# A change to a kernel

A Trainium2 kernel in raw Bass. Each change is traced through the code before it is run; then its result is given, and at the end why.

## The inputs

From the reference program:

~~~python
D_MODEL = 1024
BATCH = 1
SEQ = 512
DEPTH = 2
DEEPNORM_ALPHA = (2 * DEPTH) ** 0.25
DEEPNORM_BETA = (8 * DEPTH) ** -0.25
LN_EPS = 1e-5
CONV_CH = D_MODEL
CONV_WIDTH = 31
SSM_INNER = D_MODEL
SSM_HEAD_DIM = 64
SSM_HEADS = SSM_INNER // SSM_HEAD_DIM
SSM_GROUPS = 2
SSM_HPG = SSM_HEADS // SSM_GROUPS
SSM_STATE = 128
SSM_CONV = 4
SSM_CHUNK = 128
SSM_XBC = SSM_INNER + 2 * SSM_GROUPS * SSM_STATE
EVEN_IN = 2 * CONV_CH + SSM_INNER + SSM_XBC + SSM_HEADS
EVEN_MIX = CONV_CH + SSM_INNER
GLA_HEADS = 4
GLA_DK_TOTAL = D_MODEL // 2
GLA_DV_TOTAL = D_MODEL
GLA_DK = GLA_DK_TOTAL // GLA_HEADS
GLA_DV = GLA_DV_TOTAL // GLA_HEADS
GLA_RANK = 16
GLA_TAU = 16.0
GLA_CHUNK = 64
ODD_IN = 2 * GLA_DK_TOTAL + 2 * GLA_DV_TOTAL + GLA_RANK
MEM_LEN = 256
XA_HEADS = 4
XA_HEAD_DIM = D_MODEL // XA_HEADS
D_FF = 4 * D_MODEL
N_EVEN = (DEPTH + 1) // 2
N_ODD = DEPTH // 2
DEPTH_2 = 1
HEAD_DIM = 64
BLOCK = 128
RMS_EPS = 1e-6
SUBLN_EPS = 1e-5
A_HEADS = 4
B_HEADS = 8
B_KV_HEADS = 2
def setup_inputs(seed=0):
    out = dict(first_inputs(seed))
    for name, value in second_inputs(seed + 1).items():
        if name != "x":
            out[name + "_2"] = value
    return out
def setup_inputs(seed=0):
    import zlib
    import numpy as np
    out = dict(_drawn_inputs(seed))
    spreads = {}
    factors = {'even_conv_b': 8.0,
     'even_conv_ln_g': 8.0,
     'even_conv_ln_b': 8.0,
     'even_ssm_conv_b': 8.0,
     'even_d_skip': 8.0,
     'even_ssm_norm_g': 8.0,
     'odd_b_gate': 5.228,
     'odd_head_norm_g': 8.0,
     'b_forget_2': 8.0,
     'lambda_q1_2': 8.0,
     'lambda_k1_2': 6.87,
     'lambda_q2_2': 5.862,
     'lambda_k2_2': 4.373,
     'subln_gain_2': 4.721,
     'sinks_2': 6.835}
    for name, (base, spread) in spreads.items():
        noise = np.random.default_rng([zlib.crc32(name.encode()), seed]).standard_normal(out[name].shape)
        drawn = base * np.exp(spread * noise) if base else spread * noise
        out[name] = __import__('jax').numpy.asarray(drawn.astype(out[name].dtype))
    for name, factor in factors.items():
        out[name] = (out[name] * factor).astype(out[name].dtype)
    return out
~~~

## The kernel

This version passes the check below. Parts that the changes do not touch are left out, as marked.

~~~python
from contextlib import ExitStack
import concourse.bass as bass
from concourse import mybir
F32 = mybir.dt.float32
F32R = mybir.dt.float32r
ALU = mybir.AluOpType
ACT = mybir.ActivationFunctionType
AX = mybir.AxisListType
P = 128
T = 512
TT = T // P
D = 1024
KC = D // P
PANEL = 256
# ... lines 15 to 32 left out
P1, P2, P5, P7, P6, P4, P3 = PRODUCTS = ("a11 b11", "a12 b21", "s1 t1", "s3 t3", "s2 t2", "a22 t4", "s4 b22")
LOADED_QUARTER = {P1: (0, 0), P2: (512, 0), P5: (0, 0), P7: (0, 512), P3: (512, 512)}
SUMMED_WEIGHT = {P5: 0, P7: 1, P6: 2, P4: 3}
QUARTERED = 3
MLP_PANELS = 4 + len(PRODUCTS)
def weight_plan():
# ... lines 39 to 56 left out
    def mlp(i):
        for q in range(4):
            add(f"mlp{i}", f"mlp_w1{i}", 0, range(q * D, (q + 1) * D, PANEL), FM)
            if q < QUARTERED:
                for kind in PRODUCTS:
# ... lines 62 to 77 left out
    mlp(1)
    base = dict(a=0, b=2048, c=3328, gm=5384)
    for n, b in enumerate("abc"):
        if b == "b":
            add("qk_b", "w_in_2q", 0, [base["b"], base["b"] + PANEL], FM)
            add("kv_b", "w_in_2", 0, [base["b"] + 512], "kv")
            rows("g_b", "w_in_2", 0, base["b"] + 768, 1)
        else:
            if b == "a":
                rows("v_a", "w_in_2", 0, base[b] + D, 1)
            add(f"qk_{b}", "w_in_2", 0, range(base[b], base[b] + D, PANEL), FM)
            if b == "c":
                rows("v_c", "w_in_2", 0, base[b] + D, 1)
            g = base[b] + D + 512 + (8 if b == "c" else 0)
            rows(f"g_{b}", "w_in_2", 0, g, 1)
        g = base["gm"] + n * D
        add(f"gm_{b}", "w_in_2", 0, range(g, g + D, PANEL), FM)
        add(f"up_{b}", f"w_up_{b}_2", 0, [0, 512], UP)
    rows("w_o", "w_o_2", 0)
    return plan
PLAN = weight_plan()
NPANEL = len(PLAN)
FIRST_PANEL = {}
for _n, _p in enumerate(PLAN):
    FIRST_PANEL.setdefault(_p[0], _n)
CHUNKS = {FM: 2, TM: 2, FM_MEM: 2, TM_MEM: 1, UP: 4, "kv": 2, RMA: 0, RMB: 4,
          P1: 0, P2: 2, P5: 2, P7: 2, P6: 0, P4: 2, P3: 2}
DVE_BLOCKS = 6
CONV_STEPS = DVE_BLOCKS // 2 * (CONV_W - 1)
SHIFTS = 4
SHIFT_W = T + 28
CHUNK0, _c = [], 0
for _n, _p in enumerate(PLAN):
    if _n == FIRST_PANEL["z"] + 2:
        CONV_CHUNK = _c
        _c += KC - DVE_BLOCKS
    CHUNK0.append(_c)
    _c += CHUNKS[_p[4]]
ROW_PIECES, _r = [], 0
for _n, _p in enumerate(PLAN):
    ROW_PIECES.append(_r)
    _r += {RMA: 2, RMB: 1, P1: 2, P2: 1, P5: 1, P7: 1, P6: 2, P4: 1, P3: 1}.get(_p[4], 0)
    if _p[4] in (P1, P6):
        _q = sum(1 for p in PLAN[:_n + 1] if p[4] == P1) % QUARTERED
        _r -= _q == 0
RAW_B12, RAW_B22, RAW_T1 = RAW_SLOTS, RAW_SLOTS + 1, RAW_SLOTS + 2
RAW_AT, LOADS, _ring = [], [], 0
for _n, _p in enumerate(PLAN):
    if _p[4] in (P7, P3):
        RAW_AT.append(RAW_B12 if _p[4] == P7 else RAW_B22)
    elif _p[4] == P5:
        RAW_AT.append(RAW_T1)
    elif _p[4] in (P6, P4):
        RAW_AT.append(RAW_AT[_n - 4])
    else:
        RAW_AT.append(_ring % RAW_SLOTS)
        _ring += 1
    if _p[4] in (P5, P7, P3):
        _early = LOADS.index(_n - PRODUCTS.index(_p[4]) - 3)
        LOADS.insert(_early + 1 + (P5, P7, P3).index(_p[4]), _n)
    elif _p[3] is not None:
        LOADS.append(_n)
def free_at(n):
    kind = PLAN[n][4]
    if kind == P1:
        return 2 * (n + PRODUCTS.index(P4)) + 1
    if kind == P2:
        return 2 * (n - 1 + PRODUCTS.index(P4) + 1)
    if kind == P7:
        return 2 * (n - 3 + PRODUCTS.index(P6)) + 1
    return 2 * (n + 1)
def quarter_unit(n):
    return sum(1 for p in PLAN[:n + 1] if p[4] == P1) - 1
def unit_panel(i, q):
    return FIRST_PANEL[f"mlp{i}"] + MLP_PANELS * q + 4
def stage_chunk(name):
    return CHUNK0[FIRST_PANEL[name]]
AHEAD = dict(a=2, b=2, c=1)
def aux_plan():
    e = [("x", t, i) for t in range(TT) for i in range(2)] + [("par", i) for i in range(4)] + [("shift",)] + [("dt_rows",), ("dt",)]
    e += [("mem", j) for j in range(4)]
    def tile(c):
        return [("bc", c, q) for q in range(4)] + [("cb", c), ("xs", c, 0), ("xs", c, 1), ("bt", c)]
    e += [("acs",)] + tile(0)
    for c in range(TT):
        for g in range(2):
            e += [("yd", c, g)] + ([("yo", c, g)] if c else [])
        if c + 1 < TT:
            e += [("st", c, g) for g in range(2)] + tile(c + 1)
        e += [("yt", c, g) for g in range(2)]
    e += [("ln", "conv", i) for i in range(2)]
    def ln(name):
        return [("turn", name, k) for k in range(KC)]
    def attention(i):
        name = "x" + str(i)
        def pair(kind, hd):
            return [(name, kind, hd, j) for j in range(2)]
        def out(hd):
            return [("xpv", i, 2 * hd + j) for j in range(2)]
        return (pair("S", 0) + pair("S", 1) + pair("T", 0) + pair("T", 1) + out(0) + pair("S", 2) + out(1)
                + pair("T", 2) + pair("S", 3) + out(2) + pair("T", 3) + out(3))
    def units(name, us, ns, nt, pv=False):
        us = list(us)
        ahead = AHEAD.get(name.lower(), 1)
        out = [(name, "S", u, j) for u in us[:ahead] for j in range(ns)]
        for n, u in enumerate(us):
            turns = [(name, "T", u, j) for j in range(nt)]
            scores = [(name, "S", us[n + ahead], j) for j in range(ns)] if n + ahead < len(us) else []
            out += turns + scores if ahead == 2 else scores + turns
            if pv:
                out += [(name, "PV", u)]
            if name == "C" and u[1] < 2 and u[0] + 1 < 4:
                out += [("cb_c", 2 * u[0] + 2 + u[1])]
        return out
    def held(i):
        return [("held", i, j) for j in range(4)]
    e += ln("m0") + attention(0) + ln("a0") + held(0) + ln("f0")
    e += [("glow",), ("gate", 0), ("kend", 0)]
    for hd in range(GH):
        e += [("gate", hd + 1)] if hd + 1 < GH else []
        for t in range(TT):
            e += [("gatt", hd, t), ("gkv", hd, t, 0)] + ([("gkv", hd, t, 1)] if t + 1 < TT else [])
            e += [("go", hd, t - 1)] if t else [("gt", hd - 1, j) for j in range(2)] if hd else []
        e += [("kend", hd + 1)] if hd + 1 < GH else []
        e += [("go", hd, TT - 1)]
    e += [("gt", GH - 1, j) for j in range(2)]
    e += ln("m1") + attention(1) + ln("a1") + held(1)
    e += [("turn", "rms", t, i) for t in range(TT) for i in range(2)]
    e += units("A", [(hd, t) for hd in range(4) for t in range(TT)], 2, 1, True) + [("At", j) for j in range(4)]
    e += units("B", [(hd, t) for hd in range(4) for t in range(TT)], 2, 1, True) + [("Bt", j) for j in range(4)]
    e += [("fc_rows",), ("fc",), ("cc",), ("cb_c", 0), ("cb_c", 1)]
    e += units("C", [(pr, t) for pr in range(4) for t in range(TT)], 2, 2, True) + [("Ct", j) for j in range(4)]
    return e
AUX_PLAN = aux_plan()
AUX = {key: n for n, key in enumerate(AUX_PLAN)}
# ... lines 213 to 231 left out
def stage_end_chunk(name):
    last = max(n for n, p in enumerate(PLAN) if p[0] == name)
    return CHUNK0[last] + CHUNKS[PLAN[last][4]]
# ... lines 235 to 245 left out
def build(nc, w, out):
    with ExitStack() as ctx:
# ... lines 248 to 251 left out
            sems[name] = ctx.enter_context(nc.semaphore(name))
            return sems[name]
        raw = sb("raw", [P, RAW_SLOTS, KC, PANEL])
        w_hi = sb("w_hi", [P, W_SLOTS, KC, P], F32R)
        w_lo = sb("w_lo", [P, W_SLOTS, KC, P], F32R)
        def shared(name, shape, dt, at):
            return nc.alloc_sbuf_tensor_at(name, shape, dt, offset=at)
        x_at = nc.sbuf_base
        x_hi = sb("x_hi", [P, KC, T], F32R)
        x_lo = sb("x_lo", [P, KC, T], F32R)
        y_hi = sb("y_hi", [P, KC, T], F32R)
        y_lo = sb("y_lo", [P, KC, T], F32R)
        assert nc.sbuf_base == x_at + 4 * 4 * KC * T
        x_plain = shared("x_plain", [P, 2, KC, T], F32, x_at)
        y_plain = shared("y_plain", [P, KC * T], F32, x_at + 3 * 4 * KC * T)
        h = sb("h", [P, TT, D])
        WN = 18432
        work_at = nc.sbuf_base
        work = sb("work", [P, WN])
        assert nc.sbuf_base == work_at + 4 * WN
        memo = shared("memo", [P, 2 * KC * MEM], F32R, work_at + 4 * 10240)
        hidden_lo = shared("hidden_lo", [P, KC, T], F32R, work_at + 4 * 6144)
        s3_lo = shared("s3_lo", [P, 4, PANEL], F32R, work_at + 4 * 1024)
        par = sb("par", [P, sum(PAR_ROWS)])
        ident = sb("ident", [P, P])
        triu = sb("triu", [P, P])
        ones = sb("ones", [P, P])
        w_small = sb("w_small", [P, KC, 16])
        ws_both = sb("ws_both", [P, KC, 32], F32R)
        fold16 = sb("fold16", [32, 16])
        fold8 = sb("fold8", [16, 8])
        row16 = sb("row16", [P, 3, SH])
        cst = sb("cst", [P, 4])
        mxs = sb("mxs", [P, 3, 4])
        rs = sb("rs", [P, 3, 4])
        sm = sb("sm", [P, 20, SH])
        stats = sb("stats", [P, TT, 2, 6])
        mean_var = sb("mean_var", [P, TT, 2])
        rstd = sb("rstd", [P, 2, TT])
        lam = sb("lam", [P, 8])
        psum = [ctx.enter_context(nc.psum_tensor(f"gemm{i}", [P, 512], F32)) for i in range(GEMM_BANKS)]
        paux = [ctx.enter_context(nc.psum_tensor(f"aux{i}", [P, 512], F32)) for i in range(AUX_BANKS)]
        h_spill = nc.dram_tensor("h_spill", [P, KC * T], F32, kind="Internal").ap()
        mem_spill = nc.dram_tensor("mem_spill", [P, 2 * KC * MEM], F32R, kind="Internal").ap()
        k_spill = [nc.dram_tensor(f"k_spill{i}", [P, KC * MEM], F32, kind="Internal").ap() for i in range(2)]
        v_spill = [nc.dram_tensor(f"v_spill{i}", [P, 2 * D], F32, kind="Internal").ap() for i in range(2)]
        raw_loaded = [sem(f"raw_loaded{i}") for i in range(RAW_SLOTS + 3)]
        w_hi_ready, w_lo_ready = sem("w_hi_ready"), sem("w_lo_ready")
        chunk_done = sem("chunk_done")
        chunk_free = [sem(f"chunk_free{i}") for i in range(GEMM_BANKS)]
        aux_done = sem("aux_done")
        aux_free = [sem(f"aux_free{i}") for i in range(AUX_BANKS)]
        pieces_used = sem("pieces_used")
        row_var, row_rstd, row_xn = sem("row_var"), sem("row_rstd"), sem("row_xn")
        gain_loaded, h_full = sem("gain_loaded"), sem("h_full")
        x_ready, y_ready = sem("x_ready"), sem("y_ready")
        x_hi_done, y_hi_done = sem("x_hi_done"), sem("y_hi_done")
        act_step, dve_step, pool_step = sem("act_step"), sem("dve_step"), sem("pool_step")
        consts_ready = sem("consts_ready")
        x_loaded = [sem(f"x_loaded{t}") for t in range(TT)]
        names = ("par_loaded small_loaded rows_loaded spilled reloaded mem_loaded lam_loaded out_sent "
# ... lines 313 to 319 stand in the diff
        def area(at, *shape):
            n = 1
            for s in shape:
                n *= s
            v = work[:, at:at + n]
            if len(shape) == 2:
                v = v.rearrange("p (a b) -> p a b", b=shape[1])
            elif len(shape) == 3:
                v = v.rearrange("p (a b c) -> p a b c", b=shape[1], c=shape[2])
            return v
        par_in = area(0, 4, P)
        U = area(0, KC, T + CONV_W - 1)
        XB = area(4336, XC, T + SSM_W - 1)
        TMP = area(10516, 2, T)
        y_part = y_plain[:, :]
        mem_in = y_part[:, 0:2 * D].rearrange("p (a b) -> p a b", b=D)
        CONV_SUM = y_part[:, 0:2 * T].rearrange("p (a b) -> p a b", b=T)
        CONV_SQ = y_part[:, 2 * T:4 * T].rearrange("p (a b) -> p a b", b=T)
        CV = y_part[:, 4 * T:8 * T].rearrange("p (a b) -> p a b", b=T)
        SG = h[:, 0, :].rearrange("p (a b) -> p a b", b=T)
        SHIFTED = area(11540, 2, SHIFTS, SHIFT_W)
        SHIFT_TAPS = area(15892, 64, 32)
        SHIFT_ROWS = work[0:64, 18040:18168]
        SHIFT_COLS = area(18168, 64)
        SHIFT_MASK = area(18232, 32)
        y_mem = y_hi[:, :, :].rearrange("p a b -> p (a b)")
        MEM_HI, MEM_LO = [y_mem[:, KC * MEM * i:KC * MEM * (i + 1)].rearrange("p (a b) -> p a b", b=MEM) for i in range(2)]
        MEMO_HI, MEMO_LO = [memo[:, KC * MEM * i:KC * MEM * (i + 1)].rearrange("p (a b) -> p a b", b=MEM)
                            for i in range(2)]
        STAGE = work[:, 17408:18432]
        XS = area(11540, D)
        BT = area(12564, 2, P)
        M = area(12820, SH, P)
        XDT = area(14868, SH, SP_)
        XW = area(15892, SH, SP_)
        ST = area(16916, 2, T)
        LN = area(14848, 5, T)
        GAIN = {n: area(4096 if n == "f0" else 14848, 2, D) for n in ROW_NORMS}
        XF = [area(14336, T), area(16896, T)]
        DTR = work[0:32, 11540:12052]
        Z = h
        XQ = area(0, KC, T)
        KT = area(4096, KC, MEM)
        VM = area(6144, 2, D)
        PR = area(8192, 2, TT * MEM)
        PTX = area(10240, 2, XH, T)
        GQ = area(0, 4, T)
        GK = area(2048, 4, T)
        GVV = area(4096, 2, TT, GV)
        GG = area(6144, 2, TT, GV)
        GEB, GENB = [area(8192, T), area(12800, T)], [area(8704, T), area(13312, T)]
        GQE, GQO = [area(9216, T), area(13824, T)], [area(9728, T), area(14336, T)]
        GKT = [area(10240, TT, P), area(14848, TT, P)]
        GS = area(10752, 4, GV)
        GB = area(12288, T)
        GY = area(15360, TT, GV)
        GA = area(16640, 2, P)
        GL = area(16896, T)
        gate2 = work[0:32, 11776:12288]
        GMASK = area(17408, T)
        QK = area(0, KC, T)
# ... lines 381 to 415 left out
        def raw_value(n):
            return 16 * sum(2 if PLAN[m][4] == UP or PLAN[m][0] == "conv_in" else 4 if PLAN[m][1] == "w_in_2q" else 1
                            for m in LOADS[:LOADS.index(n) + 1] if RAW_AT[m] == RAW_AT[n])
        def raw_panel(n):
            return raw[:, RAW_AT[n], :, :]
        def raw_row(n):
            s = RAW_AT[n]
            if s == RAW_T1:
                return T1
            return QUARTERS[:, s - RAW_B12, :] if s >= RAW_B12 else raw[:, s, :, :].rearrange("p k n -> p (k n)")
# ... lines 426 to 459 left out
        def chunk_end(n):
            return CHUNK0[n] + CHUNKS[PLAN[n][4]]
        def piece(tile, s):
            return tile[:, s % W_SLOTS, :, :].rearrange("p k n -> p (k n)")
        def raw_piece(n, j):
            return raw_row(n)[:, 1024 * j:1024 * j + 1024]
# ... lines 466 to 480 left out
        def _(sp):
            def load(n):
                stage, name, row, col, kind = PLAN[n]
                s = RAW_AT[n]
                before = [m for m in LOADS[:LOADS.index(n)] if RAW_AT[m] == s]
                if before:
                    sp.wait_ge(w_lo_ready, free_at(before[-1]))
                if kind in (P5, P7, P3) and not (before and PLAN[before[-1]][0] == stage):
# ... lines 489 to 512 left out
                if kind in (RMA, RMB) or kind in PRODUCTS:
                    src = w[name][row:row + 512, col:col + 512].rearrange("(k p) n -> p k n", p=P)
                    dst = raw_row(n).rearrange("p (k n) -> p k n", n=512)
# ... lines 516 to 549 left out
            for n in LOADS[2:]:
                load(n)
                if n == 2:
                    for i, name in enumerate(("even_dt_bias", "even_a_log", "even_d_skip")):
                        sp.dma_start(row16[:, i, :], w[name].unsqueeze(0).broadcast_to([P, SH]))\
                          .then_inc(S["rows_loaded"], 16)
            for t in range(TT):
                sp.wait_ge(S["out_first"], t + 1 if t < TT - 2 else t)
                sp.wait_ge(S["out_second"], t + 1)
                sp.dma_start(out[t * P:(t + 1) * P, :], OUT[:, t, :]).then_inc(S["out_sent"], 16)
            sp.wait_ge(S["out_sent"], 16 * TT)
        @block.gpsimd
        def _(pool):
            steps = [0]
            def step(ins):
                steps[0] += 1
                ins.then_inc(pool_step, 1)
                pool.wait_ge(pool_step, steps[0])
            pool.memset(ones[:, :], 1.0)
            pool.memset(cst[:, 0:1], LN_EPS)
            pool.memset(cst[:, 1:2], RMS_EPS)
            pool.memset(ident[:, :], 0.0)
            step(pool.memset(triu[:, :], 1.0))
            step(pool.affine_select(out=ident[:, :], in_=ident[:, :], compare_op=ALU.not_equal, fill=1.0, base=0,
                                    pattern=[[-1, P]], channel_multiplier=1))
            step(pool.affine_select(out=triu[:, :], in_=triu[:, :], compare_op=ALU.is_ge, fill=0.0, base=0,
                                    pattern=[[1, P]], channel_multiplier=-1))
            pool.drain().then_inc(consts_ready, 1)
            step(pool.memset(SHIFT_ROWS, 0.0))
            for f in range(2):
                for m in range(8):
                    n = SHIFTS if m < 7 else SHIFTS - 1
                    channels = slice((DVE_BLOCKS + f) * P, (DVE_BLOCKS + f + 1) * P)
                    pool.dma_start(SHIFT_ROWS[32 * f + 4 * m:32 * f + 4 * m + 4, 0:32 * n]
                                   .rearrange("g (s c) -> g s c", c=32),
                                   w["even_conv_w"][4 * m:4 * m + n, channels].rearrange("s (g c) -> g s c", c=32))\
                        .then_inc(S["shift_weights"], 16)
            pool.memset(SHIFTED[96:128, :, :, SHIFT_W - 1:SHIFT_W], 0.0).then_inc(S["shift_ready"], 1)
            for f in range(2):
                chunk_read(pool, stage_chunk("conv_in") + 2 * (DVE_BLOCKS + f))
                for i in range(SHIFTS):
                    for g in range(4):
                        n = SHIFT_W if i < SHIFTS - 1 else SHIFT_W - 1
                        pool.dma_start(SHIFTED[32 * i:32 * i + 32, f, g, 0:n],
                                       U[32 * g:32 * g + 32, DVE_BLOCKS + f, i:i + n]).then_inc(S["shift_loaded"], 16)
            aux_read(pool, "mem", 3)
            pool.dma_start(mem_spill, y_mem).then_inc(S["mem_spilled"], 16)
            def load_memo():
                pool.dma_start(memo[:, :], mem_spill).then_inc(S["memo_loaded"], 16)
            def full_rows(n):
                name = ROW_NORMS[n]
                pool.wait_ge(gain_loaded, 32 * (n + 1))
                wait_aux(pool, ("turn", name, KC - 1))
                for t in range(TT):
                    for half in range(2):
                        cols = slice(512 * half, 512 * half + 512)
                        pool.tensor_tensor(h[:, t, cols], h[:, t, cols], GAIN[name][:, 0, cols], ALU.mult)\
                            .then_inc(h_full, 1)
                        pool.wait_ge(h_full, 16 * n + 4 * t + 2 * half + 1)
                        pool.tensor_tensor(h[:, t, cols], h[:, t, cols], GAIN[name][:, 1, cols], ALU.add)\
                            .then_inc(h_full, 1)
# ... lines 611 to 632 stand in the diff
            full_rows(0)
            wait_aux(pool, ("xpv", 0, KC - 1))
            load_memo()
            for q in range(QUARTERED):
                weight_sums(0, q)
            pool.wait_ge(w_lo_ready, 2 * (unit_panel(0, QUARTERED - 1) + len(PRODUCTS)))
            load_memo()
            full_rows(2)
            wait_aux(pool, ("gt", GH - 1, 1))
            load_memo()
            pool.wait_ge(S["o_ready"], GH)
            step(pool.iota(R, [[1, T]], base=-384, channel_multiplier=-1, allow_small_or_imprecise_dtypes=True))
            step(pool.affine_select(out=R, in_=R, compare_op=ALU.is_ge, fill=NEG, base=384,
                                    pattern=[[-1, T]], channel_multiplier=1))
            step(pool.tensor_copy(RB, R[:, 256:512]))
            step(pool.affine_select(out=RB[:, 0:P], in_=RB[:, 0:P], compare_op=ALU.is_ge, fill=NEG, base=-1,
                                    pattern=[[1, P]], channel_multiplier=-1))
            pool.drain().then_inc(consts_ready, 1)
            full_rows(3)
            for q in range(QUARTERED):
                weight_sums(1, q)
        @block.tensor
        def _(pe):
            at = dict(panel=0, chunk=0, aux=0, gate=0, mem=0, dst=None)
            def next_chunk():
                c = at["chunk"]
                if c >= GEMM_BANKS:
                    pe.wait_ge(chunk_free[c % GEMM_BANKS], c // GEMM_BANKS)
                at["chunk"] += 1
                return psum[c % GEMM_BANKS]
            def next_aux(*key):
                a = at["aux"]
                assert AUX_PLAN[a] == key, (AUX_PLAN[a], key)
                if a >= AUX_BANKS:
                    pe.wait_ge(aux_free[a % AUX_BANKS], a // AUX_BANKS)
                at["aux"] += 1
                return paux[a % AUX_BANKS]
            def w_ready(upto):
                pe.wait_ge(w_lo_ready, upto)
            def product3(dst, a_hi, a_lo, b_hi, b_lo, first, last):
                pe.matmul(dst, a_hi, b_hi, start=first, stop=False)
                pe.matmul(dst, a_hi, b_lo, start=False, stop=False)
                return pe.matmul(dst, a_lo, b_hi, start=False, stop=last)
            def gemm(stage, hi, lo, ready=None, panels=None, wide=None):
                n0 = at["panel"]
                n1 = n0 + panels if panels else n0 + sum(1 for p in PLAN if p[0] == stage)
                seen = [0]
                def operand(k):
                    if ready is not None and k >= seen[0]:
                        ready(k)
                        seen[0] = k + 1
                if wide:
                    dst = [None] * 4
                    early = [(i, k) for i in range(4) for k in range(4)]
                    if wide == "columns":
                        early.sort(key=lambda v: v[1])
                    for i, k in early + [(i, k) for i in range(4) for k in range(4, KC)]:
                        operand(k)
                        if k == 0:
                            w_ready(2 * n0 + i + 1)
                            dst[i] = next_chunk()
                        s = (2 * n0 + i) % W_SLOTS
# ... lines 695 to 698 left out
                for n in range(n0 + 2 if wide else n0, n1):
                    kind = PLAN[n][4]
                    assert PLAN[n][0] == stage
# ... lines 702 to 751 left out
            def gemm_rows(stage, hi, lo, ready=None, halves=2, normed=0, between=None, pauses=1, late=False,
                          begun=None):
                n0 = at["panel"]
# ... lines 755 to 763 left out
                for half in range(halves):
                    n = n0 + 2 * half
                    assert PLAN[n][0] == stage and PLAN[n][4] == RMA
# ... lines 767 to 790 left out
                at["panel"] = n0 + 2 * halves
# ... lines 792 to 798 left out
            def turn_rows(name, src):
                n = ROW_NORMS.index(name)
# ... lines 801 to 815 left out
            def column_ready(name, k):
                pe.wait_ge(x_ready, KC * ROW_NORMS.index(name) + k + 1)
# ... lines 818 to 889 left out
            def memory_steps(count):
                for _ in range(count):
                    n, half = FIRST_PANEL["xk0"] + at["mem"] // 2, at["mem"] % 2
                    key = PLAN[n][4] == FM_MEM
# ... lines 894 to 1055 left out
            def quarter_products(i, q, held):
                n0 = at["panel"]
                u = quarter_unit(n0)
                for kind in PRODUCTS:
                    n = n0 + PRODUCTS.index(kind)
                    assert PLAN[n][4] == kind
                    a = kind.split()[0]
                    if kind in held:
                        dst = held[kind]
                        if q == 0:
                            dst[:] = [next_aux("held", i, 2 * (kind == P6) + t) for t in range(2)]
                    else:
                        dst = [next_chunk() for _ in range(2)]
                    for j in range(2):
                        w_ready(2 * n + j + 1)
                        part = a if a in ("a11", "s3") else f"{a} {j + 1}"
                        pe.wait_ge(S["hidden_low"], len(HIDDEN_LOW) * u + HIDDEN_LOW.index(part) + 1)
# ... lines 1073 to 1088 left out
                at["panel"] = n0 + len(PRODUCTS)
            def mlp(i):
                held = {P1: [None, None], P6: [None, None]}
# ... lines 1092 to 1260 left out
            def turn_tokens(t):
                pe.wait_ge(row_xn, TT * ROW_NORMS.index("f1") + t + 1)
# ... lines 1263 to 1347 left out
            for t in range(TT):
                ins = summed_columns(dst[:, 8 * t:8 * t + 8], NC[0:16, t * P:(t + 1) * P], fold8[:, :])
            ins.then_inc(aux_done, 1)
            gemm_rows("g_c", x_hi, x_lo, halves=1)
            chunk_read(pe, stage_end_chunk("v_c") - 1)
            pe.wait_ge(S["log_ready"], GH + 1)
            dst = next_aux("cc")
            for t in range(TT):
                for s in range(t + 1):
                    ins = pe.matmul(dst[:, 8 * t:8 * t + 8], (triu if s == t else ones)[:, :], sm[:, s, 0:8],
                                    start=(s == 0), stop=(s == t))
            ins.then_inc(aux_done, 1)
            def scores_c(u):
                pr, t = u
                for g in range(2):
                    a = 64 * g
                    pe.matmul(next_aux("C", "S", u, g)[:, 0:(t + 1) * P], QK[a:a + 64, pr, t * P:(t + 1) * P],
                              QK[a:a + 64, 4 + pr, 0:(t + 1) * P], start=True, stop=True).then_inc(aux_done, 1)
            def turns_c(u, dst, g):
                e = unit_slot("c", u)
                for kt in range(u[1] + 1):
                    ins = turn(dst[:, kt * P:(kt + 1) * P], EX[:, e, g, kt * P:(kt + 1) * P])
                return ins
            def values_c(u, dst):
                pr, t = u
                for g in range(2):
                    s = slice((2 * pr + g) * 64, (2 * pr + g) * 64 + 64)
                    for kt in range(t + 1):
                        ins = pe.matmul(dst[:, 64 * g:64 * g + 64], pair_weights(u, g)[:, kt * P:(kt + 1) * P],
                                        BV[:, kt, s], start=(kt == 0), stop=(kt == t))
                return ins
            def key_sums(hd):
                dst = next_aux("cb_c", hd)
                for t in range(TT):
                    ins = turn(dst[:, t * P:(t + 1) * P], sm[:, 4 + t, hd:hd + 1].broadcast_to([P, P]))
                ins.then_inc(aux_done, 1)
            def next_key_sums(u):
                if u[1] < 2 and u[0] + 1 < 4:
                    key_sums(2 * u[0] + 2 + u[1])
            aux_read(pe, "cc")
            key_sums(0)
            key_sums(1)
            units("c", [(pr, t) for pr in range(4) for t in range(TT)], scores_c, turns_c, values_c, next_key_sums)
            turned_output("Ct", "c", 2)
            gemm_rows("w_o", x_hi, x_lo,
                      ready=lambda k: pe.wait_ge(x_ready, KC * 5 + UP_ORDER.index(k) + 1))
            assert at["panel"] == NPANEL and at["aux"] == len(AUX_PLAN)
        @block.scalar
        def _(act):
            at = dict(step=0, split=0, gate=0, ln=0, sq=0, high=0)
            def step(ins):
                at["step"] += 1
                ins.then_inc(act_step, 1)
                act.wait_ge(act_step, at["step"])
            def product_done(n):
                i, q = (0 if PLAN[n][0] == "mlp0" else 1), quarter_unit(n) % QUARTERED
                if q == QUARTERED - 1:
                    act.wait_ge(aux_done, AUX[("held", i, 1 + 2 * (PLAN[n][4] == P6))] + 1)
                else:
                    act.wait_ge(pieces_used, ROW_PIECES[n] + 2)
            def split_chunk():
                s = at["split"]
# ... lines 1410 to 1416 stand in the diff
                        done = (s - W_SLOTS) // 2
                        if PLAN[done][4] in (FM, FM_MEM):
                            act.wait_ge(chunk_done, CHUNK0[done] + (s % 2) + 1)
                        elif PLAN[done][4] == UP:
                            act.wait_ge(chunk_done, CHUNK0[done] + 2 * (s % 2) + 2)
                        elif PLAN[done][4] == RMA:
                            act.wait_ge(pieces_used, ROW_PIECES[done] + s % 2 + 1)
                        elif PLAN[done][4] == RMB and s % 2 == 0:
                            act.wait_ge(pieces_used, ROW_PIECES[done] + 1)
                        elif PLAN[done][4] in PRODUCTS and s % 2 == 0:
                            act.wait_ge(pieces_used, ROW_PIECES[done] + 1)
                        elif PLAN[done][4] in (P1, P6):
                            product_done(done)
                        else:
                            act.wait_ge(chunk_done, chunk_end(done))
                    if PLAN[n][4] in (RMA, RMB) or PLAN[n][4] in PRODUCTS:
                        act.activation(piece(w_hi, s), raw_piece(n, s % 2), ACT.Copy).then_inc(w_hi_ready, 1)
                    else:
                        act.activation(w_hi[:, s % W_SLOTS, :, :],
                                       raw_panel(n)[:, :, (s % 2) * P:(s % 2 + 1) * P],
                                       ACT.Copy).then_inc(w_hi_ready, 1)
                    at["split"] += 1
            def split_to(panel):
                while at["split"] < min(2 * panel + 2, 2 * NPANEL):
                    split_chunk()
            def split_more():
                split_to(at["split"] // 2)
            def split_chunks(upto):
                while at["split"] < min(upto, 2 * NPANEL):
                    split_chunk()
            def rows_split(stage, base=0, half=0, normed=0):
                split_chunks(2 * (FIRST_PANEL[stage] + base + 2 * half) + (7 - normed if half else 7))
            def operand_hi(dst, src, done, scale=1.0):
                act.activation(dst, src, ACT.Identity, scale=scale).then_inc(done, 1)
            def square(dst, k, src):
                if k >= 2:
                    act.wait_ge(S["sum_in"], at["sq"] - 1)
                act.activation(dst[:, k % 2, :], src, ACT.Square).then_inc(S["sq_ready"], 1)
                at["sq"] += 1
            def conv_squares(f):
                if f < DVE_BLOCKS:
                    act.wait_ge(S["conv_sum"], f + 1)
                else:
                    chunk_read(act, CONV_CHUNK + f - DVE_BLOCKS)
                square(CONV_SQ, f, U[:, f, CONV_W - 1:])
            def logs():
                act.preload_act_table_set("natural_log_exp_and_others")
            def normalised(dst, gain, bias, func=ACT.Identity, eps=0, rms=False, after=None, more=True,
                           beside=None):
                n = at["ln"]
                if more:
                    split_more()
                logs()
                act.wait_ge(S["ln_var"], n + 1)
                step(act.activation(LN[:, 2, :], LN[:, 1, :], ACT.Ln, bias=cst[:, eps:eps + 1]))
                act.activation(LN[:, 2, :], LN[:, 2, :], ACT.Exp, scale=-0.5).then_inc(S["ln_rstd"], 1)
                at["ln"] += 1
                for k in range(KC):
                    act.wait_ge(S["ln_xn"], KC * n + k + 1)
                    if rms:
                        act.activation(dst(k), LN[:, 3 + k % 2, :], func, scale=gain(k)).then_inc(S["h_ready"], 1)
                    else:
# ... lines 1479 to 1490 left out
            def load_gain(name):
                n = ROW_NORMS.index(name)
# ... lines 1493 to 1495 left out
            def row_scale(name, t):
                act.wait_ge(row_var, TT * ROW_NORMS.index(name) + t + 1)
# ... lines 1498 to 1837 left out
            def quarter_hidden(i, q):
                first = FIRST_PANEL[f"mlp{i}"] + MLP_PANELS * q
                n0 = unit_panel(i, q)
                u = quarter_unit(n0)
                hidden = 32 * i + KC * q
                def high(name):
                    if name in ("a11", "a2 1", "a2 2"):
                        act.wait_ge(S["hid_relu"], hidden + {"a11": 4, "a2 1": 6, "a2 2": 8}[name])
                    else:
                        act.wait_ge(S["hidden_sum"], len(HIDDEN_SUMS) * u + HIDDEN_SUMS.index(name) + 1)
                    assert at["high"] == len(HIDDEN_HIGH) * u + HIDDEN_HIGH.index(name)
                    at["high"] += 1
                    act.activation(high_at(name), plain_at(name), ACT.Copy).then_inc(S["hidden_high"], 1)
                def negate(kind):
                    n = n0 + PRODUCTS.index(kind)
                    act.wait_ge(raw_loaded[RAW_AT[n]], raw_value(n))
                    for half in range(2):
                        if kind == P2:
                            act.wait_ge(w_lo_ready, 2 * n + half + 1)
                        act.activation(raw_piece(n, half), raw_piece(n, half), ACT.Copy, scale=-1.0)\
                           .then_inc(S["negated"], 1)
                for k in range(KC):
# ... lines 1860 to 1867 left out
                    elif k == 4:
                        high("s3")
                        negate(P7)
# ... lines 1871 to 1876 left out
                split_chunks(2 * n0 + 4)
                high("s1 2")
                split_chunks(2 * n0 + 5)
                high("s2 2")
                split_chunks(2 * n0 + 6)
                product_done(n0)
                high("s4 1")
                split_chunks(2 * n0 + 7)
                high("s4 2")
                negate(P2)
                split_chunks(2 * n0 + 2 * len(PRODUCTS))
# ... lines 1888 to 2206 left out
        def _(dve):
# ... lines 2208 to 2212 left out
            def split_chunk():
                s = at["split"]
                if s < 2 * NPANEL:
                    dve.wait_ge(w_hi_ready, s + 1)
                    if PLAN[s // 2][4] in (RMA, RMB) or PLAN[s // 2][4] in PRODUCTS:
                        dve.tensor_tensor(piece(w_lo, s), raw_piece(s // 2, s % 2), piece(w_hi, s).bitcast(F32),
                                          ALU.subtract).then_inc(w_lo_ready, 1)
                    else:
                        half = slice((s % 2) * P, (s % 2 + 1) * P)
                        dve.tensor_tensor(w_lo[:, s % W_SLOTS, :, :], raw_panel(s // 2)[:, :, half],
                                          w_hi[:, s % W_SLOTS, :, :].bitcast(F32), ALU.subtract)\
                           .then_inc(w_lo_ready, 1)
# ... lines 2225 to 2317 left out
            def normal_row(name, t):
                dve.wait_ge(row_rstd, TT * ROW_NORMS.index(name) + t + 1)
# ... lines 2320 to 2323 left out
            def columns(name, ks, beside=lambda k: None):
                r = ROW_NORMS.index(name) * KC
# ... lines 2326 to 2632 left out
            def product_rows(i, q, kind):
                n = unit_panel(i, q) + PRODUCTS.index(kind)
                sums = area(SUMS_AT[i], 2, 2, T)
                for t in range(2):
                    c = CHUNK0[n] + t
                    bank = wait_chunk(dve, c)
                    if kind in (P5, P7):
                        v = sums[:, int(kind == P7), t, :]
# ... lines 2641 to 2645 left out
                    v = h[:, t + 2 * (kind == P4), (T if kind == P3 else 0):(D if kind == P3 else T)]
                    sign = ALU.subtract if kind == P4 else ALU.add
# ... lines 2648 to 2651 left out
            def held_rows(i, t):
# ... lines 2653 to 2657 left out
                for kind in (P2, P5, P7, P4, P3):
                    chunk_read(dve, CHUNK0[n + PRODUCTS.index(kind)] + t)
# ... lines 2660 to 2672 left out
            def quarter_hidden(i, q):
                first = FIRST_PANEL[f"mlp{i}"] + MLP_PANELS * q
                n0 = unit_panel(i, q)
                u = quarter_unit(n0)
                hidden = 32 * i + KC * q
                def sum_of(name):
# ... lines 2679 to 2681 left out
                    t0, t1 = slice(0, PANEL), slice(PANEL, T)
                    out, a, b, sign = {"s1": (HIDDEN[:, j, t1], HIDDEN[:, j, t1], HIDDEN[:, j2, t1], ALU.add),
                                       "s2": (HIDDEN[:, j, t0], HIDDEN[:, j, t1], HIDDEN[:, j, t0], ALU.subtract),
                                       "s3": (S3, HIDDEN[:, j, t0], HIDDEN[:, j, t1], ALU.subtract),
                                       "s4": (HIDDEN[:, j2, t0], HIDDEN[:, j2, t0], HIDDEN[:, j, t0], ALU.subtract)}[name[:2]]
                    n = len(HIDDEN_SUMS) * u + HIDDEN_SUMS.index(name)
                    assert at["hsum"] == n
                    if name[:2] in ("s2", "s4"):
                        dve.wait_ge(S["hidden_sum"], n)
                    if name[:2] == "s4":
                        dve.wait_ge(S["hidden_low"], len(HIDDEN_LOW) * u + HIDDEN_LOW.index("a12" + name[2:]) + 1)
                    dve.tensor_tensor(out, a, b, sign).then_inc(S["hidden_sum"], 1)
                    at["hsum"] += 1
                def low(name):
                    source = "a2" + name[3:] if name[:3] in ("a12", "a22") else name
                    dve.wait_ge(S["hidden_high"], len(HIDDEN_HIGH) * u + HIDDEN_HIGH.index(source) + 1)
                    assert at["hlow"] == len(HIDDEN_LOW) * u + HIDDEN_LOW.index(name)
                    at["hlow"] += 1
                    dve.tensor_tensor(low_at(name), plain_at(name), high_at(name).bitcast(F32), ALU.subtract)\
                       .then_inc(S["hidden_low"], 1)
# ... lines 2702 to 2711 left out
                for k in range(KC):
                    split_chunks(2 * first + k + 4)
                    if k == 0 and q:
                        product_rows(i, q - 1, P3)
# ... lines 2716 to 2737 left out
                split_chunks(2 * n0 + 4)
                low("s1 2")
                sum_of("s4 2")
                split_chunks(2 * n0 + 5)
                low("s2 2")
                low("a22 2")
                split_chunks(2 * n0 + 6)
                low("s4 1")
                split_chunks(2 * n0 + 7)
                low("s4 2")
                split_chunks(2 * n0 + 8)
                if q == 0:
                    dve.wait_ge(h_full, 16 * (3 * i + 2))
                product_rows(i, q, P2)
                split_chunks(2 * n0 + 9)
                product_rows(i, q, P5)
                split_chunks(2 * n0 + 10)
                split_chunks(2 * n0 + 11)
                product_rows(i, q, P7)
                split_chunks(2 * n0 + 14)
                split_chunks(2 * n0 + 16)
                product_rows(i, q, P4)
            def mlp(i):
# ... lines 2761 to 2764 left out
                for k in range(KC):
                    split_to(FIRST_PANEL[st] + MLP_PANELS * q + k // 2 + 1)
                    if k == 0:
                        product_rows(i, q - 1, P3)
# ... lines 2769 to 2929 left out
            for n_, b in enumerate("abc"):
                B = b.upper()
                for stage in (f"qk_{b}", f"kv_{b}", "" if b == "a" else f"v_{b}", f"g_{b}"):
# ... lines 2933 to 2942 left out
                    if stage in FIRST_PANEL:
                        for n in range(FIRST_PANEL[stage], len(PLAN)):
                            if PLAN[n][0] == stage:
# ... lines 2946 to 3079 left out
                for i, f in enumerate(UP_ORDER):
                    n0 = FIRST_PANEL[f"up_{b}"]
                    dve.wait_ge(S["gate_ready"], KC * n_ + i + 1)
                    c = CHUNK0[n0] + i
# ... lines 3084 to 3141 left out
~~~

## The check

Each version is built for the chip and then run in the instruction-level simulator with its race detector on. The run must end, and the outputs must be finite and agree with the reference within bounds. A version can fail by a data race, a semaphore race, a deadlock, NaN or inf, wrong values, a read of memory that it has not written, or a refusal by the build. The simulator fills memory that was never written with NaN and refuses most reads of bytes that still belong to an earlier tile.

## Change 1, to the kernel above

~~~diff
--- before.py
+++ after.py
@@ -313,7 +313,7 @@
                  "a_ready ws_ready gained out_rstd rms_rstd final_loaded first_half out_first out_second dt_abs dt_soft dta_ready seg_ready dte_ready decay_ready skip_ready m_ready xdt_ready xw_ready state_ready "
                  "conv_sum xbc_conv xbc_ready gated ssm_rstd y_gated sq_ready sum_in ln_var ln_rstd ln_xn "
                  "conv_first shift_weights shift_loaded shift_ready xbc_first mem_spilled memo_loaded k_out v_out kv_loaded h_ready ln_hi hid_relu unit_max unit_exp p_ready log_ready b_ready eb_ready qkt_ready  "
-                 "negated weight_sum hidden_sum hidden_high hidden_low "
+                 "negated weight_sum_1 weight_sum_2 hidden_sum hidden_high hidden_low "
                  "gla_rstd o_ready lam_sum lam_ready ya_rstd y_squared gate_ready y_tm_ready c_abs c_soft merged_ready").split()
         S = {n: sem(n) for n in names}
         block = ctx.enter_context(nc.Block())
@@ -611,22 +611,28 @@
             def weight_sums(i, q):
                 n0 = unit_panel(i, q)
                 u = quarter_unit(n0)
-                b11, b21, t1, b12, b22 = (raw_row(n0 + PRODUCTS.index(kind)) for kind in (P1, P2, P5, P7, P3))
+                b11, b21, t1, b12, b22 = ([raw_piece(n0 + PRODUCTS.index(kind), half) for half in range(2)]
+                                          for kind in (P1, P2, P5, P7, P3))
+                summed = (S["weight_sum_1"], S["weight_sum_2"])
                 def landed(kind):
                     n = n0 + PRODUCTS.index(kind)
                     pool.wait_ge(raw_loaded[RAW_AT[n]], raw_value(n))
                 landed(P5)
-                pool.wait_ge(S["negated"], 4 * u + 2)
-                pool.dma_start(t1, b12, accum_op=ALU.add).then_inc(S["weight_sum"], 16)
+                for half in range(2):
+                    pool.wait_ge(S["negated"], 4 * u + half + 1)
+                    pool.dma_start(t1[half], b12[half], accum_op=ALU.add).then_inc(summed[half], 16)
                 landed(P3)
-                pool.wait_ge(S["weight_sum"], 64 * u + 16)
-                pool.dma_start(b12, b22, accum_op=ALU.add).then_inc(S["weight_sum"], 16)
-                pool.wait_ge(w_lo_ready, 2 * (n0 + PRODUCTS.index(P1) + 1))
-                pool.wait_ge(S["weight_sum"], 64 * u + 32)
-                pool.dma_start(b11, b12, accum_op=ALU.add).then_inc(S["weight_sum"], 16)
-                pool.wait_ge(S["negated"], 4 * u + 4)
-                pool.wait_ge(S["weight_sum"], 64 * u + 48)
-                pool.dma_start(b21, b11, accum_op=ALU.add).then_inc(S["weight_sum"], 16)
+                for half in range(2):
+                    pool.wait_ge(summed[half], 64 * u + 16)
+                    pool.dma_start(b12[half], b22[half], accum_op=ALU.add).then_inc(summed[half], 16)
+                for half in range(2):
+                    pool.wait_ge(w_lo_ready, 2 * (n0 + PRODUCTS.index(P1)) + half + 1)
+                    pool.wait_ge(summed[half], 64 * u + 32)
+                    pool.dma_start(b11[half], b12[half], accum_op=ALU.add).then_inc(summed[half], 16)
+                for half in range(2):
+                    pool.wait_ge(S["negated"], 4 * u + 3 + half)
+                    pool.wait_ge(summed[half], 64 * u + 48)
+                    pool.dma_start(b21[half], b11[half], accum_op=ALU.add).then_inc(summed[half], 16)
             pool.wait_ge(S["mem_spilled"], 16)
             pool.wait_ge(S["reloaded"], 16)
             load_memo()
@@ -1410,7 +1416,7 @@
                 if s < 2 * NPANEL:
                     n = s // 2
                     if PLAN[n][4] in SUMMED_WEIGHT:
-                        act.wait_ge(S["weight_sum"], 64 * quarter_unit(n) + 16 * SUMMED_WEIGHT[PLAN[n][4]] + 16)
+                        act.wait_ge(S[f"weight_sum_{s % 2 + 1}"], 64 * quarter_unit(n) + 16 * SUMMED_WEIGHT[PLAN[n][4]] + 16)
                     else:
                         act.wait_ge(raw_loaded[RAW_AT[n]], 16 if s == 0 else raw_value(n))
                     if s >= W_SLOTS:
~~~

### Trace

1. The diff, hunk by hunk.
 - Names: semaphore `weight_sum` becomes `weight_sum_1` and `weight_sum_2`, one semaphore more.
 - `weight_sums`: the four accumulating DMAs per unit over whole 2048-element rows become eight over 1024-element halves. They touch T1, the b12 and b22 slots, and the ring slots of P1 and P2. The waits on `negated`, `w_lo_ready` and the sums become per half.
 - ACT `split_chunk`: a summed panel's piece s waits on the semaphore of half s % 2, threshold unchanged.

2. Names and shapes. `raw_piece(n, j)` is `raw_row(n)[:, 1024 * j:1024 * j + 1024]`, defined in `build` before the blocks. A raw slot holds KC*PANEL = 8*256 = 2048 elements, so halves 0 and 1 cover it. `split_chunk` and `negate` already use the same halves. The DMAs are fp32 SBUF to SBUF, issued from gpsimd, which is where the Trainium skill's DMA page puts accumulate. Each destination element is named once. No printed line still uses `S["weight_sum"]`; omitted lines cannot be judged.

3. Counting, unit u = 0. On `weight_sum_1`, T1 gives 16, b12 gives 32, b11 gives 48 and b21 gives 64. `weight_sum_2` is the same. The waits 64u+16, +32, +48 match. ACT waits 16 for P5, 32 for P7, 48 for P6 and 64 for P4, through SUMMED_WEIGHT 0 to 3. For u = 1 these are 80, 96, 112, 128; for u = 5, the last, 336 to 384. The counts agree.

4. Can increments of two DMAs on one semaphore mix? Inside a unit each DMA of a half waits for the previous one's full 16. Between units, the first DMA waits `negated` 4u+1. ACT issues that negation only after `split_chunks(2 * n0 + 2 * len(PRODUCTS))` of the previous unit, whose P4 pieces waited 64 on both semaphores. The full count stands before the next unit's increments, so this closes.

5. The first two sums. `negate(P7)` brings `negated` to 4u+1 for half 0 and 4u+2 for half 1, and the pool waits `4 * u + half + 1`, so each T1 half reads a finished negated half. The b12 half is then rewritten after `summed[half]` reaches 64u+16, which ends the T1 DMA's read of it. `landed(P3)` covers b22. Good.

6. The third sum writes b11[half]. `w_lo_ready` of 2*n0+half+1 means that DVE has subtracted P1's piece, and DVE waited for w_hi of that piece, so both readers are through. `b12[half]` is final at 64u+32. P7's own split only reads b12, and so does this DMA.

7. The fourth sum. `negate(P2)` waits `2 * n + half + 1` before each half, then gives 4u+3 and 4u+4. The pool waits `4 * u + 3 + half`. Correct. No new circular wait appears: each half waits for no more than the whole did.

8. Next question: who overwrites these slots, and do those waits still cover both halves? SP `load` waits `w_lo_ready` at `free_at(before[-1])`. P6 and P4 reuse the P1 and P2 slots without a load, so the freeing rule stays with P1 and P2.
 - P1: 2*(n0+5)+1, so P4's piece 0 is done.
 - P2: 2*(n0+6), both P4 pieces.
 - P7: `2 * (n - 3 + PRODUCTS.index(P6)) + 1` = 2*(n0+4)+1, so P6's piece 0 only.
 - P5: 2*(n0+3). P3: 2*(n0+7).

9. P7's rule before the change: P6's piece 0 was made after `weight_sum` reached 64u+48, hence after the whole b11 += b12 had read all of b12. Now piece s = 2*(n0+4) is even and waits only `weight_sum_1` >= 64u+48. The DMA `b11[1] += b12[1]` reports on `weight_sum_2`. The largest value ACT has waited for on that semaphore by then is 64u+32, from P7's piece 1. So `w_lo_ready` = 2*(n0+4)+1 does not show that b12[1] has been read, yet the load of the next P7 writes the whole b12 slot.

10. Does queue order help? Half 0 is issued before half 1, so even a FIFO would say nothing of half 1 from half 0's completion. The Trainium skill's DMA page says that only the full completion count orders DMAs; the load is also issued by SP.

11. Could an earlier SP wait close it? LOADS puts P5', P7', P3' of the next quarter after its second FM panel. P5' waits 2*(n0+3), which is too low. P3' waits 2*(n0+7) but comes after P7'. The first two FM panels F0' and F1' wait by ring position; the ring order is F0 F1 F2 F3 P1 P2 F0' F1'. RAW_SLOTS is in an omitted line.
 - With 4 or more slots, F1' waits for F3 or older, far too low, so step 9 stands open.
 - With 3, F1' takes P1's slot and waits 2*(n0+5)+1. That includes P6's piece 1, so b12 is covered.
 - With 2, F0' takes P1's slot, with the same effect.

12. For 2 or 3 slots, then, look at b11. The fourth sum reads b11[1] in `b21[1] += b11[1]`, reported on `weight_sum_2` = 64u+64. F0' or F1' overwrites P1's slot after 2*(n0+5)+1, which is P4's piece 0, gated by `weight_sum_1` >= 64u+64 alone. The read of b11[1] is not ordered before that load. Either ring size leaves one slot open; with 4 or more, P3' precedes F2', so b11 is covered there while b12 is not.

13. The omitted lines 489 to 512 of `load` begin with a branch for P5, P7, P3 whose earlier user is of another stage. For q = 0 to 1 of mlp0 the stage is the same, so its condition is false. Later omitted lines of `load` might hold more waits and cannot be seen. P2, P3 and P5 stay covered: their thresholds include both pieces of the last reader.

14. Weighing. Arithmetic, counts and deadlock order hold. The fault met first is the load of the next quarter's P7 (or of P1's ring slot) beside the half 1 accumulating DMA that still reads it, at mlp0's quarter 0 to 1. Its order rested on one semaphore covering both halves. The values may well come out right in simulated time, but nothing orders the two accesses, so the forecast is a data race.

Verdict before the run: it fails with a data race (chance of passing: 12 in 100).

### Result

The version failed with a data race.

~~~text
RaceCondition: Single-core race (core 0)
WRITE(raw) without proper synchronization with prior op READ(raw) that updates weight_sum_2 to 64, but this WRITE only waited on weight_sum_2 >= 48. Both are SDMA packets (numbered per (queue, engine) ring, over the whole run, in the order their producers registered them): prior is packets on SWDGE queue 0 (qPoolDynamic) engines 0,1,2,3,4,5,6,7,8,9,10,11,12,13,14,15 (#58 on engine 0); current is packets on HWDGE queue of SP (qSPDynamicHW) engines 0,1,2,3,4,5,6,7,8,9,10,11,12,13,14,15 (#82 on engine 0): different DMA queues, and nothing but a waited semaphore orders packets across queues. Remed [cut]
Prior Instruction I-611 :  PL DMACopy wait:S[weight_sum_2]>=48 out=[dt.float32@raw_set+3072:[[4096, 128], [1, 1024]]] in=[dt.float32@raw_set+1024:[[4096, 128], [1, 1024]]] queue=qPoolDynamic mode=Copy oob_is_err=True cce_op=AluOpType.add single_packet=False ant_dge_precooked=False  update:S[weight_sum_2]+=16
Current Instruction I-198 :  SP DMACopy wait:S[w_lo_ready]>=111 out=[dt.float32@raw_set:[[4096, 128], [256, 8], [1, 256]]] in=[dt.float32@in_mlp_w1_dram_set+1024:[[4096, 128], [524288, 8], [1, 256]]] queue=qSPDynamicHW mode=Copy oob_is_err=True cce_op=AluOpType.bypass single_packet=False ant_dge_precooked=True  update:S[raw_loaded0]+=16
Prior Instruction Traceback:
  File 
~~~

## Trying a fix

Step 12 found it. The 4096-element pitch makes RAW_SLOTS 2. I-611 is `b21[1] += b11[1]`, taking weight_sum_2 to 64; I-198 overwrites P1's slot after w_lo_ready 111 = 2*(50+5)+1, P4's piece 0. P1's threshold must include piece 1; P7's has step 9's slip.

~~~diff
--- before.py
+++ after.py
@@ -141,9 +141,9 @@
     kind = PLAN[n][4]
     if kind == P1:
-        return 2 * (n + PRODUCTS.index(P4)) + 1
+        return 2 * (n + PRODUCTS.index(P4) + 1)
     if kind == P2:
         return 2 * (n - 1 + PRODUCTS.index(P4) + 1)
     if kind == P7:
-        return 2 * (n - 3 + PRODUCTS.index(P6)) + 1
+        return 2 * (n - 3 + PRODUCTS.index(P6) + 1)
     return 2 * (n + 1)
 def quarter_unit(n):
~~~

The load now waits for 112, which includes P4's piece 1 and so `weight_sum_2` >= 64. P7's threshold likewise gains P6's piece 1. No cycle appears: F1' already waits for 112, and P4's splits need neither F0' nor P7'. No semaphore or space is added. The remaining risk is a left-out reuse of T1 or the b12 and b22 slots that relied on one whole-row sum. Chance of passing: 88 in 100.

The patched version passed the check.

The run confirms the patched thresholds together; the patched version was not run on a chip. The P1 line cures the race. It gives up the start of the next panel load beside P4's piece 1. The P7 line was not tested alone and adds no order with two slots, since the panel load ahead of it in SP's order already waits past 110. The forecast's remaining risk was a guess at left-out lines.

## Why change 1 failed

The deciding rule, that only a waited semaphore orders DMAs across queues, stands in the message and in the Trainium skill's DMA page. In the kernel before change 1, one `weight_sum` >= 64u+64 covered the whole row, so piece 0 sufficed.

A chip is exposed too: the new weights could replace b11's half before it is added. Whether that corrupts a result was not tried.

The trace in hindsight. Step 12 decided it: its case of two or three slots holds. The message settles the open doubt of step 11: two slots, hence F0'.

Step 14 is false where it ranks first "the load of the next quarter's P7": SP had already waited 111 for F0', past the 110 of P6's piece 1, so b12 was read. Its bracket "(or of P1's ring slot)" holds the true fault. So with two slots the P7 load was no fault; the patched version only makes its own wait, 110, say so.

Steps 11 to 13 rested on left-out lines and said so. The recounted numbers, 336 to 384 for u = 5 and the `free_at` values, hold.

To carry over. When one completion semaphore is split by halves, recheck every buffer-free threshold that proved completion through a single piece: the overwrite must be ordered after the completion on each half's semaphore that covers an access to the buffer. A threshold that includes the piece that waited on each such semaphore gives this, and so does a direct wait or an earlier wait of the same issuer, as for P7's load here.
